# A change to a kernel

A Trainium2 kernel in Tile. Each change is traced through the code before it is run; then its result is given, and at the end why.

## The inputs

From the reference program:

~~~python
D_MODEL = 2048
BATCH = 1
SEQ = 256
DEPTH = 1
D_MIX = D_MODEL
ATTN_WIDTH = D_MIX // 2
SSM_WIDTH = D_MIX - ATTN_WIDTH
DIFF_HEAD_DIM = 64
N_DIFF_HEADS = ATTN_WIDTH // (2 * DIFF_HEAD_DIM)
SSM_GROUP = 16
N_SSM_GROUPS = SSM_WIDTH // SSM_GROUP
SSM_STATE = 64
D_FF = ((8 * D_MODEL) // 3 + 255) // 256 * 256
Q_BLOCK = 128
DT_MIN = 1e-3
DT_MAX = 1e-1
LN_EPS = 1e-5
RMS_EPS = 1e-5
DEEPNORM_ALPHA = (2 * DEPTH) ** 0.25
DEEPNORM_BETA = (8 * DEPTH) ** -0.25
FFN_RES_WEIGHT = 0.5
N_SUBLAYERS = 3
IN_COLS = 3 * ATTN_WIDTH + SSM_WIDTH
kernel_name = 'hymba_style_diffattn_s5_macaron_deepnorm_adaln'
~~~

The reference program's inputs, by name, type and shape:

~~~text
x: float32 [1, 256, 2048]
c: float32 [1, 2048]
w_cond: float32 [1, 2048, 18432]
b_cond: float32 [1, 18432]
ffn1_w1: float32 [1, 2048, 5632]
ffn1_w3: float32 [1, 2048, 5632]
ffn1_w2: float32 [1, 5632, 2048]
w_in: float32 [1, 2048, 4096]
lambda_q1: float32 [1, 64]
lambda_k1: float32 [1, 64]
lambda_q2: float32 [1, 64]
lambda_k2: float32 [1, 64]
subln_g: float32 [1, 128]
ssm_a_re: float32 [1, 64, 64]
ssm_a_im: float32 [1, 64, 64]
ssm_log_dt: float32 [1, 64]
ssm_b_re: float32 [1, 64, 64, 16]
ssm_b_im: float32 [1, 64, 64, 16]
ssm_c_re: float32 [1, 64, 16, 64]
ssm_c_im: float32 [1, 64, 16, 64]
ssm_d: float32 [1, 1024]
glu_w: float32 [1, 1024, 1024]
glu_b: float32 [1, 1024]
w_out: float32 [1, 2048, 2048]
ffn2_w1: float32 [1, 2048, 5632]
ffn2_w3: float32 [1, 2048, 5632]
ffn2_w2: float32 [1, 5632, 2048]
ln_g: float32 [1, 3, 2048]
ln_b: float32 [1, 3, 2048]
~~~

## The kernel

This version passes the check below. Parts that the changes do not touch are left out, as marked.

~~~python
import math
from contextlib import ExitStack
import numpy as np
import concourse.bass as bass
import concourse.tile as tile
from concourse import mybir
from concourse.masks import make_identity
F32 = mybir.dt.float32
F32R = mybir.dt.float32r
I32 = mybir.dt.int32
AF = mybir.ActivationFunctionType
ALU = mybir.AluOpType
AX = mybir.AxisListType
D = 2048
T = 256
F = 5632
NK = D // 128
# ... lines 18 to 27 left out
DL = 2
DP = 0
RAW = 4
AHEAD = 4
KEEP = ((20, 21, 22, 23), (16, 17, 18, 19))
NT1 = 24
NS = 16
GV_RING = 52
NT2 = 20
LIM = (3.0, 100.0, 100.0, 100.0)
GVM = (0.57, 0.68, 0.85, 0.4)
LAG = 8.0
S5_WAIT = 1.7
BG_AT = 70
GV_END = 256
GA = (20, 24)
UNITS = ([("p", 0, q) for q in range(4)] + [("g", 2, h) for h in range(2)] + [("p", 3, q) for q in range(4)]
         + [("g", 5, h) for h in range(2)] + [("p", 6, q) for q in range(4)] + [("g", 8, h) for h in range(2)])
AFF = (1, 70)
O_AT = (61, 69)
H_AT = 21
AV_AT = (57, 65)
S5_AT = 17
S5_STEP = 4
X_AT = (239, 240, 244, 250)
# ... lines 53 to 61 stand in the diff
    def __init__(self, engine):
        self.engine, self.ops = engine, []
    def __getattr__(self, name):
        def call(out, *a, **k):
            n = 1
            for d in out.shape[1:]:
                n *= d
            self.ops.append((max(0.18, 0.07 + n / 960.0), lambda: getattr(self.engine, name)(out, *a, **k)))
        return call
    def take(self):
        ops, self.ops = self.ops, []
        return ops
class Meter:
    FAST = ("tensor_copy", "tensor_scalar", "memset")
    def __init__(self, engine):
        self.engine, self.t = engine, 0.0
    def __getattr__(self, name):
        f = getattr(self.engine, name)
        def call(*a, **k):
            x = k["out"] if "out" in k else a[0]
            if name in ("matmul", "transpose"):
                n = x.shape[-1]
                self.t += (n + 32) / 2400.0 if name == "matmul" and a[1].dtype == F32R else max(n, 100) / 1170.0
            else:
                if name in ("tensor_reduce", "bn_stats"):
# ... lines 87 to 97 left out
def tile_layer(tc, A, out):
    nc = tc.nc
    V, S, PE, SP, GP = Meter(nc.vector), nc.scalar, Meter(nc.tensor), nc.sync, nc.gpsimd
    with ExitStack() as ctx:
# ... lines 102 to 105 left out
        dram = ctx.enter_context(tc.tile_pool(name="dram", bufs=1, space=bass.MemoryType.DRAM))
        psp = ctx.enter_context(tc.tile_pool(name="psp", bufs=8, space=bass.MemoryType.PSUM))
        ctx.enter_context(tc.manual_schedule())
        def psum():
            return psp.tile([128, 512], F32, tag="ps", name="ps")
        def slab(name, dt=F32):
            return sb.tile([128, D], dt, tag="slab", name=name, bufs=NSLAB)
        def small(shape, name, bufs=2, dt=F32, tag=None):
            return tmp.tile(shape, dt, tag=tag or name, name=name, bufs=bufs)
        def w1(shape, name):
            return small(shape, name, 5, tag="w1")
        def w2(shape, name):
            return small(shape, name, 3, tag="w2")
# ... lines 119 to 125 left out
        sc = sb.tile([128, D], F32, tag="sc", name="sc")
        SP.dma_start(sc[0:1, :], A["c"])
# ... lines 128 to 130 left out
        GP.memset(mask, 0.0)
        for c0 in (0, 256):
            GP.affine_select(out=mask[:, c0:c0 + 128], in_=mask[:, c0:c0 + 128], compare_op=ALU.is_ge, fill=NEG,
# ... lines 134 to 137 left out
        SP.dma_start(cst, A["cst"])
# ... lines 139 to 144 left out
        ones = w1([1, 128], "ones")
        V.memset(ones, 1.0)
        one = w1([1, 1], "one")
        S.activation(one, ones[:, 0:1], AF.Silu)
        scT = small([128, NK], "scT", 1)
        onesr = small([1, 128], "onesr", 5, F32R, tag="w1")
# ... lines 151 to 155 left out
        for h in range(2):
            x = sc[0:1, h * 1024:(h + 1) * 1024]
            S.copy(ch[h], x)
            V.tensor_tensor(cl[h], x, ch[h].bitcast(F32), op=ALU.subtract)
        S.activation(scT, cT, AF.Silu)
        for q in range(4):
            p, cs = psum(), slice(q % 2 * 512, q % 2 * 512 + 512)
# ... lines 163 to 166 left out
        growD = dram.tile([3, D], F32, tag="growD", name="growD")
        scrA = dram.tile([8, 128, 1024], F32, tag="scrA", name="scrA")
        scrB = dram.tile([8, 128, D], F32, tag="scrB", name="scrB")
        KD = dram.tile([8, 128, 128], F32, tag="KD", name="KD")
        sD = dram.tile([1024, 4, 64], F32, tag="sD", name="sD")
# ... lines 172 to 181 left out
        GS = {b: small([128, NK], f"gs{b}", 1) for b in (0, 3, 6)}
        BT = {b: small([128, NK], f"bt{b}", 1) for b in (0, 3, 6)}
        def gv_load(k):
            while gv_n["load"] < min(k, len(gv_order), gv_n["cap"]):
# ... lines 186 to 193 left out
                for h in range(2) if whole else (j % 2,):
                    x = t[:, h * 1024:(h + 1) * 1024] if whole else gvp.tile([128, 1024], F32, tag="gv", name="gv", bufs=GVB)
                    SP.dma_start(x, src[:, h * 1024:(h + 1) * 1024])
                    gv_tiles[gv_n["load"]] = t if whole else x
                    gv_n["load"] += 1
        def gv_step():
# ... lines 200 to 203 left out
            if j == 0:
                st["acc"] = small([128, NS], "acc")
# ... lines 206 to 224 left out
        def finish(u, acc, j0, j1):
            _, blk, i = u
            ks = slice(4 * i + j0, 4 * i + j1)
# ... lines 228 to 235 left out
            if blk:
                sub = blk // 3 - 1
                lb = small([128, 4], "lb")[:, 0:j1 - j0]
                V.tensor_tensor(lb, lnbT[:, sub, ks], gs, op=ALU.mult)
                V.tensor_tensor(gs, gs, lngT[:, sub, ks], op=ALU.mult)
# ... lines 241 to 245 left out
        def gv_end(u, acc):
# ... lines 247 to 250 left out
            sub, P = blk // 3, {}
            def total():
                P["g"] = g = small([128, 8], "gcol")
# ... lines 254 to 257 left out
            def turned():
                P["p"] = psum()[0:8, 0:128]
                PE.transpose(P["p"], P["g"], ident)
            def store():
                g = w1([8, 128], "grow")
                V.tensor_scalar(g, P.pop("p"), 1.0 if sub == 1 else 0.5, None, op0=ALU.mult)
                GP.dma_start(growD[sub:sub + 1, i * 1024:(i + 1) * 1024].rearrange("o (a b) -> (o a) b", b=128), g)
# ... lines 265 to 267 left out
            gv_later(DL + 4, turned)
            gv_later(DL + 5, store)
        def modulate(blk, q, j0=0, j1=4):
# ... lines 271 to 273 left out
            for k in range(4 * q + j0, 4 * q + j1):
                def go(k=k):
                    f, hi, lo = w1([128, T], "uf"), kx(st["U"][0], k), kx(st["U"][1], k)
                    S.activation(f, x[:, (k % 4) * T:(k % 4 + 1) * T], AF.Identity, scale=GS[blk][:, k:k + 1],
                                 bias=BT[blk][:, k:k + 1])
                    S.copy(hi, f)
                    late.append((lo, f, hi))
                if blk:
                    put(kx(st["U"][0], k), kx(st["U"][1], k), x[:, (k % 4) * T:(k % 4 + 1) * T],
# ... lines 283 to 291 left out
        def pay_late():
            while late:
                lo, f, hi = late.pop(0)
                V.tensor_tensor(lo, f, hi.bitcast(F32), op=ALU.subtract)
        pending = []
        def gv_later(n, f):
# ... lines 298 to 302 left out
            stream.later(n, go)
        def gv_until(*key):
            while key not in st:
# ... lines 306 to 339 left out
        def pslab(name, dt=F32):
            return st["ph"].tile([128, D], dt, tag="pslab", name=name)
        def vexp(V, o, x, take, n=NG):
# ... lines 343 to 345 left out
            V.tensor_scalar(k, k, MAGIC, None, op0=ALU.subtract)
# ... lines 347 to 356 left out
        def vsincos(V, so, co, x, take):
            k, r, z, a, b, s, c, e = (take() for _ in range(8))
            V.tensor_scalar(k, x, 2.0 / math.pi, MAGIC, op0=ALU.mult, op1=ALU.add)
            V.tensor_scalar(k, k, MAGIC, None, op0=ALU.subtract)
# ... lines 361 to 373 left out
            V.tensor_scalar(e, e, MAGIC, None, op0=ALU.subtract)
# ... lines 375 to 378 left out
            V.tensor_tensor(a, a, b, op=ALU.subtract)
# ... lines 380 to 386 left out
            V.tensor_tensor(co, co, e, op=ALU.subtract)
        def cmul(V, ore, oim, ar, ai, br, bi, t1, t2, conj_im=False):
            V.tensor_tensor(t1, ar, br, op=ALU.mult)
            V.tensor_tensor(t2, ai, bi, op=ALU.mult)
            V.tensor_tensor(ore, t1, t2, op=ALU.add if conj_im else ALU.subtract)
            V.tensor_tensor(t1, ar, bi, op=ALU.mult)
            V.tensor_tensor(t2, ai, br, op=ALU.mult)
            if conj_im:
                V.tensor_tensor(oim, t2, t1, op=ALU.subtract)
            else:
                V.tensor_tensor(oim, t1, t2, op=ALU.add)
        def s5_prep():
# ... lines 399 to 417 left out
            E.tensor_tensor(ki, ki, v, op=ALU.subtract)
# ... lines 419 to 440 left out
            def begin():
# ... lines 442 to 444 left out
                GP.memset(W["b"][:, 0:1024], 0.0)
                for x in W["f"]:
                    GP.memset(x[:, 0:1280], 0.0)
                W["dI"] = W["f"][0][:, 1280:1536].rearrange("p (b x) -> p b x", b=8)
                for g in range(4):
                    sl = slice(32 * g, 32 * g + 32)
# ... lines 451 to 454 left out
            def quarter(q):
                def load():
                    GP.dma_start(W["f"][1][:, 1280:1792].rearrange("p (k x) -> p k x", k=4),
                                 A["s5bc"][:, :, q * 128:(q + 1) * 128])
                return load
            def quarter_ops(q):
                g0 = 8 * q
                def go():
                    B = [v3(W["f"][1][:, 1280:1792], i) for i in range(4)]
# ... lines 464 to 478 left out
                    powers(w[:, :, 0:3], [w[:, r, 3] for r in range(2)], W["down"], ALU.subtract, ALU.add)
                    powers(c, (B[2], t[2]), W["up"], ALU.add, ALU.subtract)
                    bg5[0:0] = E.take()
                return go
            def pads(b, e):
                def go():
                    X = W["X"][b % 2].rearrange("p (r g j e h) -> p r g j e h", r=2, g=4, j=4, e=2)
                    Fv = W["f"][b % 2][:, 0:1280].rearrange("p (r g k e h) -> p r g k e h", r=2, g=4, k=5, e=2)
                    gs = slice(4 * (b % 2), 4 * (b % 2) + 4)
                    ps_ = slice(e * 64, e * 64 + 64)
                    for r in range(2):
                        src = W["a"][ps_, r * 512:(r + 1) * 512].rearrange("p (j g h) -> p g j h", j=4, h=16)
                        S.copy(X[ps_, r, :, :, e, :], src[:, gs])
                        src = W["a"][ps_, 1024 + r * 512:1024 + (r + 1) * 512].rearrange("p (j g h) -> p g j h",
                                                                                        j=4, h=16)
                        S.copy(Fv[ps_, r, :, 1:5, e, :], src[:, gs])
                        S.copy(Fv[ps_, r, :, 0, e, :], W["c0"][r][ps_, gs, :])
                return go
            def mats(b):
                def go():
                    X, Fb, est = W["X"][b % 2], W["f"][b % 2], W["est"]
                    for r in range(2):
# ... lines 501 to 504 left out
                        S.copy(est[:, r * 512:(r + 1) * 512], p)
# ... lines 506 to 514 left out
                    ks = small([128, 128], "ks", 2)
                    S.copy(ks, pk[:, 0:128])
                    GP.tensor_tensor(ks[:, 0:32], ks[:, 0:32], W["dI"][:, b, :], op=ALU.add)
                    GP.dma_start(KD[b], ks)
                return go
            def tables(hf):
                g0 = 16 * hf
                def go():
                    if hf == 0:
# ... lines 524 to 536 left out
                    for l, (q1, q2) in enumerate(W["q"]):
# ... lines 538 to 542 left out
                        E.tensor_tensor(z[:, 0], z[:, 0], t[:, 1], op=ALU.subtract)
                        E.tensor_tensor(z[:, 1], z[:, 1], t[:, 0], op=ALU.add)
                    def store():
                        d = scrB[4 * hf:4 * hf + 4, :, 1280:2048].rearrange("b p (r x) -> p b r x", r=3)
                        for r in range(3):
                            src = W["cs"][:, r * 1024:(r + 1) * 1024] if r < 2 else W["rt"][:, 0:1024]
                            GP.dma_start(d[:, :, r, :], src.rearrange("p (b x) -> p b x", b=4))
                        if hf == 1:
# ... lines 551 to 564 left out
        def lam_prep():
            lamv = w1([128, 4, 64], "lamv")
            SP.dma_start(lamv, A["lamv"].rearrange("(o a) b -> o a b", o=1).to_broadcast([128, 4, 64]))
            stream.later(6, lambda: lam_rest(lamv))
        def lam_rest(lamv):
            pr = w1([128, 2, 64], "lampr")
            V.tensor_tensor(pr, lamv[:, 0:4:2, :], lamv[:, 1:4:2, :], op=ALU.mult)
            sm, ex = small([128, 2], "lams", 1), small([128, 2], "lame", 1)
            V.tensor_reduce(sm, pr, axis=AX.X, op=ALU.add)
            vexp(V, ex, sm, cells(w1([128, 256], "lamc")), 2)
            V.tensor_tensor(lam, ex[:, 0:1], ex[:, 1:2], op=ALU.subtract)
            V.tensor_scalar(lam, lam, LAMBDA_INIT, None, op0=ALU.add)
        class Stream:
            def __init__(self):
                self.jobs, self.q, self.raws, self.parts = [], [], {}, {}
# ... lines 580 to 582 left out
            def later(self, n, f):
                self.due.setdefault(self.done + n, []).append(f)
            def add(self, jobs):
                self.q += jobs
            def load_to(self, k):
                while self.ld < min(k, len(self.q), self.limit):
                    t = ring.tile([128, CH], F32, tag="raw", name="raw", bufs=RAW)
                    src = self.q[self.ld].src
                    SP.dma_start(t if len(src.shape) == 2 else t.rearrange("p (a b) -> p a b", a=src.shape[1]), src)
                    self.raws[self.ld] = t
                    self.ld += 1
            def split_to(self, k, whole=True):
                while self.sp < min(k, len(self.q), self.limit):
# ... lines 596 to 603 left out
                    S.copy(hi, raw)
# ... lines 605 to 609 left out
            def pay(self):
                while self.owed:
                    lo, raw, hi = self.owed.pop(0)
                    V.tensor_tensor(lo, raw, hi.bitcast(F32), op=ALU.subtract)
# ... lines 614 to 640 left out
        stream = Stream()
        def pairs(name):
            return [slab(name + "h", F32R) for _ in range(2)], [slab(name + "l", F32R) for _ in range(2)]
        def kx(tiles, k, t0=0, t1=T):
            return tiles[k // 8][:, (k % 8) * T + t0:(k % 8) * T + t1]
        def put(hi, lo, src, scale, bias, on_act=0):
            f = w1([128, T], "uf")
            S.activation(f, src, AF.Identity, scale=scale, bias=bias)
            if on_act:
                S.copy(hi, f)
            else:
                V.tensor_copy(hi, f)
            V.tensor_tensor(lo, f, hi.bitcast(F32), op=ALU.subtract)
# ... lines 654 to 664 left out
        def form_b1(p, hi, lo, AH, AL, k0, t, first, last, c0=0, c1=512):
            ts = slice(t * 128, t * 128 + 128)
            p = p[:, 0:c1 - c0]
            for i in range(2):
                w = hi[:, i * 512 + c0:i * 512 + c1]
                PE.matmul(p, kx(AH, k0 + i, ts.start, ts.stop), w, start=first and i == 0, stop=False, skip_group_check=True)
                PE.matmul(p, kx(AL, k0 + i, ts.start, ts.stop), w, start=False, stop=False, skip_group_check=True)
            for i in range(2):
                PE.matmul(p, kx(AH, k0 + i, ts.start, ts.stop), lo[:, i * 512 + c0:i * 512 + c1],
# ... lines 674 to 681 left out
        def last_block(B, ops, db, sub):
            held = []
            def mk(k0, first, last, src, hold=True):
                def mm(hi, lo):
# ... lines 686 to 694 left out
                    ln_token(sub, 0)
# ... lines 696 to 702 left out
                    ln_token(sub, 1)
# ... lines 704 to 706 left out
            return w[:, h * CH:(h + 1) * CH]
        def newton(o, sd, hv, q):
            V.reciprocal(o, sd)
            if o.shape[-1] == 1:
                V.scalar_tensor_tensor(out=q, in0=o, scalar=hv, in1=o, op0=ALU.mult, op1=ALU.mult)
            else:
                V.tensor_tensor(q, o, o, op=ALU.mult)
                V.tensor_tensor(q, q, hv, op=ALU.mult)
            V.scalar_tensor_tensor(out=o, in0=q, scalar=1.5, in1=o, op0=ALU.add, op1=ALU.mult)
        def residual(t, db, p, c0=0, c1=512):
            cs = slice(db * 512 + c0, db * 512 + c1)
            Y = st["Y"][t]
            r = w2([128, 512], "r")[:, 0:c1 - c0]
            V.tensor_tensor(r, p[:, 0:c1 - c0], st["G"][:, cs], op=ALU.mult)
            V.tensor_tensor(Y[:, cs], r, Y[:, cs], op=ALU.add)
            for c in range(cs.start, cs.stop, 256):
                V.bn_stats(st["st"][t][:, c // 256, :], Y[:, c:c + 256])
        def ln_token(sub, t):
            Y = st["Y"][t]
            mv = small([128, 2], "mv")
            V.bn_aggr(mv, st["st"][t])
            ve, rs = small([128, 1], "ve"), small([128, 1], "rs")
            V.tensor_scalar(ve, mv[:, 1:2], EPS, None, op0=ALU.add)
            sd, hv = small([128, 1], "sd1"), small([128, 1], "hv")
# ... lines 731 to 750 stand in the diff
                    S.activation(Y[:, cs], Y[:, cs], AF.Identity, scale=rs, bias=nm)
                else:
                    V.tensor_scalar(Y[:, cs], Y[:, cs], mv[:, 0:1], rs, op0=ALU.subtract, op1=ALU.mult)
            for q in range(4):
                if q < NOW[t]:
                    normalise(q)
                else:
                    st["norm", q, t] = lambda q=q: normalise(q)
        def load_affine(sub, new, h):
            if h == 0:
                st["gb"] = new("gb"), new("bb")
            cs = slice(h * 1024, (h + 1) * 1024)
            for x, n in zip(st["gb"], ("lng", "lnb")):
                SP.dma_start(x[:, cs], A[n][sub:sub + 1, cs].to_broadcast([128, 1024]))
        def turn(ks, then, idle=(0, 0)):
            ps = {}
            for k2 in ks:
                for t in range(2):
                    st.pop(("norm", k2 // 2, t), lambda: None)()
            for t in range(2):
                for k2 in ks:
                    if t == 0:
                        ps[k2] = psum()
                    for i in range(2):
                        PE.transpose(ps[k2][:, i * 256 + t * 128:i * 256 + (t + 1) * 128],
                                     st["Y"][t][:, (2 * k2 + i) * 128:(2 * k2 + i + 1) * 128], ident)
                    if t == 1:
                        then(k2, ps[k2])
# ... lines 779 to 787 left out
        def turn_mod(blk):
            def then(k2, p):
                gv_until("ready", blk, k2 // 2)
                for i in range(2):
                    k = 2 * k2 + i
                    put(kx(st["U"][0], k), kx(st["U"][1], k), p[:, i * T:(i + 1) * T],
                        GS[blk][:, k:k + 1], BT[blk][:, k:k + 1], i)
            return then
        def affine(t, q, last):
            def go():
                gb, bb = st["gb"]
                cs = slice(q * 1024, (q + 1) * 1024)
                Y = st["X"][t][:, cs]
                V.tensor_tensor(Y, Y, gb[:, cs], op=ALU.mult)
                def add():
                    V.tensor_tensor(Y, Y, bb[:, cs], op=ALU.add)
                    if last:
                        st.pop("gb")
                stream.later(1, add)
            return go
        def new_stats():
            st["st"] = [small([128, 8, 6], f"st{t}", 1) for t in range(2)]
        def ffn(w13, wd, blk, passes, tiles, kept):
            jobs = []
            B = {}
            def mk_ko(i, b, m, kp):
# ... lines 814 to 821 left out
                    form_b(B["ko", b, m], hi, lo, *st["U"], 2 * kp, first and 2 * kp == k0, last and 2 * kp + 2 == k1)
                def post():
                    if keep or not last:
                        return
                    ps = B.pop(("ko", b, m))
                    if i == n and ("sum", b) not in B:
                        if m == 0:
                            B["s", b] = gated(ps)
                        else:
                            up_post(B.pop(("s", b)), ps, 4 * b)
                        return
                    if m == 0 and ("sum", b) not in B:
                        B["sum", b] = (pslab if b in ((1, 2) if blk else (3, 4)) else slab)("kosum")
                    a = [B["sum", b][:, (2 * m + t) * 512:(2 * m + t + 1) * 512] for t in range(2)]
                    for t in range(2):
                        if ("added", b, m) not in B:
                            S.copy(a[t], ps[t])
                        else:
                            V.tensor_tensor(a[t], ps[t], a[t], op=ALU.add)
                    B["added", b, m] = True
                    if i < n:
                        return
                    if m == 0:
                        B["a", b] = a
                        stream.later(1, lambda: gated(a, a))
# ... lines 847 to 853 stand in the diff
            def order(i):
                bs = [b for b in range(tiles // 4) if 4 * b not in kept]
                return bs if (len(passes) - 1 - i) % 2 == 0 else bs[::-1]
            def hold(b, s, ps):
                B["held", b] = [w2([128, 512], "sg") for _ in range(2)]
                for t in range(2):
                    V.tensor_tensor(B["held", b][t], s[t], ps[t], op=ALU.mult)
            def gated(ps, s=None):
                s = s or [w2([128, 512], "sg") for _ in range(2)]
# ... lines 863 to 873 stand in the diff
                    p = psum()
                    for j in range(2):
                        for t in range(2):
                            PE.transpose(p[:, j * T + t * 128:j * T + t * 128 + 128],
                                         s[t][:, (2 * i + j) * 128:(2 * i + j + 1) * 128], ident)
                    hh, hl = (kx(x, slot + 2 * i, 0, 2 * T) for x in st["H"])
# ... lines 880 to 886 stand in the diff
                        B["ps", m] = [psum(), psum()]
                    form_b(B["ps", m], hi, lo, *st["U"], 2 * kp, kp == 0, kp == 7)
                def post():
                    if m == 0:
                        B["s"] = gated(B.pop(("ps", 0)))
                    else:
                        up_post(B.pop("s"), B.pop(("ps", 1)), slot)
                return Job(mm, halves(w13[b, m, kp // 2], kp % 2), post if kp == 7 else None)
            def mk_down(pi, db, c, nch, f):
                def mm(hi, lo):
                    if c == 0:
                        B["pd"] = [psum(), (psum(), psum()) if pi == 2 and db == 3 else psum()]
                    form_b(B["pd"], hi, lo, *st["H"], c * 2, c == 0, c == nch - 1)
                def post():
                    cs = slice(db * 512, (db + 1) * 512)
                    if pi == 0 and db == 0:
                        st["Y"] = [slab("Y"), slab("Y")]
                    for t in range(2):
                        p, y = B["pd"][t], st["Y"][t][:, cs]
                        if pi == 0:
                            S.copy(y, p)
                        elif pi == 1:
                            V.tensor_tensor(y, p, y, op=ALU.add)
                        else:
# ... lines 911 to 917 left out
            def load_z(db):
                def go():
                    cs = slice(db * 512, (db + 1) * 512)
# ... lines 921 to 925 left out
                    if blk == 0:
                        for t in range(2):
                            SP.dma_start(st["X"][t][:, cs], A["x"][t * 128:(t + 1) * 128, cs])
                    GP.dma_start(st["G"][:, cs], growD[blk // 3:blk // 3 + 1, cs].to_broadcast([128, 512]))
                return go
            def z(db):
                def go():
                    cs = slice(db * 512, (db + 1) * 512)
                    def add():
                        for t in range(2):
                            y = st["Y"][t][:, cs]
# ... lines 937 to 940 left out
                    for t in range(2):
                        y = st["Y"][t][:, cs]
                        V.tensor_tensor(y, y, st["G"][:, cs], op=ALU.mult)
                    stream.later(1, add)
                return go
            tail = last_block(B, lambda: st["H"], 3, blk // 3)
            for i, (k0, k1) in enumerate(passes):
                n = len(jobs)
# ... lines 949 to 951 left out
                jobs += [mk_ko(i, b, m, kp) for kp in kps for b in bs[:c] for m in range(2)]
                jobs += [mk_ko(i, b, m, kp) for b in bs[c:] for m in range(2) for kp in kps]
                if i or blk:
                    jobs[n].pre.append(lambda k0=k0, k1=k1: [gv_until("ready", blk, q) for q in range(k0 // 4, k1 // 4)])
            for pi, (f0, nf) in enumerate(PIECES):
                n = len(jobs)
                for s in range(max(0, min(tiles - f0, nf)), nf, 4):
                    jobs += [mk_up((f0 + s) // 4, m, kp, s) for m in range(2) for kp in range(8)]
                if pi == 1:
                    for s in range(0, tiles - f0, 4):
                        b = 4 + s // 4
                        if 4 * b not in kept:
                            jobs[n].pre.append(lambda b=b, s=s: turn_up(B.pop(("held", b)), s, 0))
                            continue
                        jobs[n + s].post.append(lambda b=b: B.update({("s", b): gated(B.pop(("ko", b, 0)))}))
                        jobs[n + s + 1].post.append(
                            lambda b=b, s=s: up_post(B.pop(("s", b)), B.pop(("ko", b, 1)), s))
                for db in range(4):
                    for c in range(nf // 2):
                        jobs.append(mk_down(pi, db, c, nf // 2, f0 + 2 * c))
            for db in range(4):
                jobs[X_AT[db]].post.append(load_z(db))
                jobs[Z_AT[db]].post.append(z(db))
            return jobs
        def mixer():
            jobs = []
            M = {}
            def chain(*fs):
                def go(i=0):
                    if fs[i]:
                        fs[i]()
                    if i + 1 < len(fs):
                        stream.later(1, lambda: go(i + 1))
                return go
            def mk_s(t, hf):
# ... lines 987 to 993 stand in the diff
                            PE.matmul(p, w, kx(st["U"][0], 8 * hf + k), start=first and k == 0, stop=False,
                                      skip_group_check=True)
                            PE.matmul(p, w, kx(st["U"][1], 8 * hf + k), start=False, stop=False, skip_group_check=True)
                        for k in ks:
                            PE.matmul(p, lo[:, k * 128:(k + 1) * 128], kx(st["U"][0], 8 * hf + k), start=False,
                                      stop=hf == 1 and k == 7, skip_group_check=True)
                    if hf or t >= AHEAD:
                        some(p, hi, lo, range(8), hf == 0 and t % 2 == 0)
                        return
                    some(p, hi, lo, range(4), t % 2 == 0)
                    M.setdefault("held", []).append((p, hi, lo))
                    between(t)
                    if t == AHEAD - 1:
                        for i, x in enumerate(M.pop("held")):
# ... lines 1008 to 1018 stand in the diff
                            M["U4"] = slab("U4")
                        for i in range(4):
                            GP.dma_start(
                                M["U4"][32 * i:32 * i + 32, h * 1024:(h + 1) * 1024]
                                .rearrange("p (g c) -> p g c", c=64),
                                sD[h * 512:(h + 1) * 512, i, :].rearrange("(g p) c -> p g c", p=32))
                return Job(mm, halves(A["win_a"][t], hf), post if hf else None, hold=not hf and t < AHEAD - 1)
            def mk_qk(h, which, hf):
                def mm(hi, lo):
                    if hf == 0:
                        M["ps"] = psum()
                    form_a(M["ps"][:, 0:256], hi, lo, *st["U"], 8 * hf, hf == 0, hf == 1)
                def post():
                    if h == 0:
                        M[which] = slab(which)
                    S.copy(M[which][:, h * T:(h + 1) * T], M["ps"][:, 0:256])
                return Job(mm, halves(A["win_a"][8 + 2 * h + (which == "k")], hf), post if hf else None)
            def mk_v(db, c):
                def mm(hi, lo):
                    if c == 0:
                        M["pd"] = [psum(), psum()]
                    form_b(M["pd"], hi, lo, *st["U"], c * 2, c == 0, c == 7)
                def post():
                    if db == 0:
                        M["v"] = slab("v")
                    for t in range(2):
                        S.copy(M["v"][:, t * 1024 + db * 512:t * 1024 + (db + 1) * 512], M["pd"][t])
                return Job(mm, halves(A["win_v"][db, c // 2], c % 2), post if c == 7 else None)
            def s5_load(b):
                def go():
                    if b < 2:
                        M["e", b] = slab("s5e")
                        GP.memset(M["e", b][:, 1024:1536], 0.0)
                    e, m = M["e", b % 2], st["ph"].tile([128, D], F32, tag="s5m", name="s5m")
                    GP.dma_start(e[:, 0:1024], scrA[b])
                    GP.dma_start(m, scrB[b])
                    for j in range(4):
                        GP.dma_start(
# ... lines 1057 to 1060 left out
            def s5_batch(b):
                X = {}
# ... lines 1063 to 1078 left out
                def scan():
                    a, c = X["a"], X["c"]
                    V.tensor_tensor(a[:, 0, :], a[:, 0, :], c[:, 1, :], op=ALU.add)
                    V.tensor_tensor(a[:, 1, :], a[:, 1, :], c[:, 0, :], op=ALU.subtract)
# ... lines 1083 to 1085 left out
                def back():
# ... lines 1087 to 1091 left out
                    V.tensor_tensor(h[:, 0, :, 1:64], a[:, 0, :].rearrange("p (g c) -> p g c", c=64)[:, :, 0:63],
                                    d[:, 1, :].rearrange("p (g c) -> p g c", c=64)[:, :, 0:63], op=ALU.subtract)
                    V.tensor_tensor(h[:, 1, :, 1:64], a[:, 1, :].rearrange("p (g c) -> p g c", c=64)[:, :, 0:63],
                                    d[:, 0, :].rearrange("p (g c) -> p g c", c=64)[:, :, 0:63], op=ALU.add)
                def leave():
# ... lines 1097 to 1107 left out
                    y = w1([128, 4, 64], "y4")
                    S.copy(y, p[:, 0:256].rearrange("p (g c) -> p g c", c=64))
# ... lines 1110 to 1116 left out
            def load_y():
                M["g"] = st["ph"].tile([128, D], F32, tag="s5m", name="g")
                M["yt"] = st["ph"].tile([128, D], F32, tag="s5m", name="yt")
                for t in range(8):
                    GP.dma_start(M["yt"][:, t * T:(t + 1) * T], yD[t * 128:(t + 1) * 128].rearrange("p i c -> p (i c)"))
            def gelu(ts):
                def go():
                    for t in ts:
                        S.activation(M["g"][:, t * T:(t + 1) * T].rearrange("p (c i) -> p i c", i=4),
                                     M["yt"][:, t * T:(t + 1) * T].rearrange("p (i c) -> p i c", i=4),
                                     AF.Gelu_apprx_tanh)
                    if ts[-1] == 7:
                        M.pop("yt")
                return go
            def g_hi(i):
                def go():
                    if i == 0:
                        M["gh"], M["gl"] = [slab("gh", F32R)], [slab("gl", F32R)]
                    cs = slice(i * 1024, (i + 1) * 1024)
                    S.copy(M["gh"][0][:, cs], M["g"][:, cs])
                return go
            def g_lo(i):
                def go():
                    cs = slice(i * 1024, (i + 1) * 1024)
                    V.tensor_tensor(M["gl"][0][:, cs], M["g"][:, cs], M["gh"][0][:, cs].bitcast(F32), op=ALU.subtract)
                return go
            def head(h):
                X = {}
                parts = (slice(0, 128), slice(128, 384))
                def scores():
                    q, k = M["q"], M["k"]
                    X["p"] = []
                    for c in range(2):
                        p = psum()
                        rows = slice(64 * c, 64 * c + 64)
                        PE.matmul(p[:, 0:128], q[rows, h * T:h * T + 128], k[rows, h * T:h * T + 128],
                                  start=True, stop=True)
                        PE.matmul(p[:, 128:384], q[rows, h * T + 128:h * T + 256], k[rows, h * T:(h + 1) * T],
                                  start=True, stop=True)
                        X["p"].append(p)
                def top():
                    X["pr"] = pr = st["ph"].tile([128, 2, 384], F32, tag="pr", name="pr")
                    mx = small([128, 2, 2], "mx")
# ... lines 1160 to 1163 left out
                    X["nb"] = nb = small([128, 2, 2], "nb")
                    V.tensor_scalar(nb, mx, -0.125, None, op0=ALU.mult)
                def exps():
                    pr, nb = X["pr"], X["nb"]
                    X["sm"] = sm = small([128, 2, 2], "sm")
                    for c in range(2):
                        for t, cs in enumerate(parts):
                            S.activation(pr[:, c, cs], pr[:, c, cs], AF.Exp, scale=0.125, bias=nb[:, c, t:t + 1],
                                         accum_out=sm[:, c, t:t + 1])
                def inv():
                    X["ri"], X["nl"] = ri, nl = small([128, 2, 2], "ri"), small([128, 2], "nl")
                    V.reciprocal(ri, X["sm"])
                    V.tensor_scalar(nl, ri[:, 1, :], lam, -1.0, op0=ALU.mult, op1=ALU.mult)
                def scale():
# ... lines 1178 to 1185 left out
                def w_turn():
# ... lines 1187 to 1190 left out
                    S.copy(M["q"][:, h * T:(h + 1) * T], p[:, 0:256])
                    S.copy(M["k"][:, h * T:h * T + 128], p[:, 256:384])
                def av():
                    w = [M["q"][:, h * T:h * T + 128], M["q"][:, h * T + 128:(h + 1) * T], M["k"][:, h * T:h * T + 128]]
# ... lines 1195 to 1199 left out
                    if h == 0:
                        M["ssq"] = small([128, 16], "ssq", 1)
                    for t in range(2):
                        jk = w1([128, 128], "jk")
# ... lines 1204 to 1210 left out
                return chain(scores, top, exps, inv, scale, diff, None, w_turn), av
            def o_scale(h0, h1):
                n, X = 2 * (h1 - h0), {}
                def var():
                    X["ve"] = small([128, n], "ove")
                    V.tensor_scalar(X["ve"], M["ssq"][:, 2 * h0:2 * h1], 1.0 / 128.0, EPS, op0=ALU.mult, op1=ALU.add)
                def root():
                    X["sd"] = small([128, n], "osd")
                    S.activation(X["sd"], X["ve"], AF.Sqrt)
                def inv():
                    M["rs", h0] = small([128, n], "ors")
                    V.tensor_scalar(X["ve"], X["ve"], -0.5, None, op0=ALU.mult)
                    newton(M["rs", h0], X["sd"], X["ve"], small([128, n], "oq"))
                return var, root, inv
            def o_norm(h0, h1, base):
                def go():
                    rs = M["rs", base]
                    for h in range(h0, h1):
                        for t in range(2):
                            o = M["v"][:, t * 1024 + h * 128:t * 1024 + (h + 1) * 128]
                            V.tensor_scalar(o, o, rs[:, 2 * (h - base) + t:2 * (h - base) + t + 1], None, op0=ALU.mult)
# ... lines 1232 to 1245 left out
            def mk_glu(j):
                def mm(hi, lo):
                    M["ps"] = psum()
                    form_a(M["ps"][:, 0:256], hi, lo, M["gh"], M["gl"], 0, True, True)
                def post():
                    s, h = w1([128, T], "sg"), w1([128, T], "h")
# ... lines 1252 to 1254 left out
                    S.activation(s, M["ps"][:, 0:256], AF.Sigmoid, bias=glub[:, j:j + 1])
                    stream.later(1, lambda: V.tensor_tensor(h, s, M["g"][:, j * T:(j + 1) * T], op=ALU.mult))
                    stream.later(2, lambda: S.copy(hh, h))
                    stream.later(3, lambda: V.tensor_tensor(hl, h, hh.bitcast(F32), op=ALU.subtract))
                return Job(mm, halves(A["gluw"][j // 2], j % 2), post)
            order = (0, 1, 4, 5, 6, 7, 2, 3)
            M["n"] = 8
            tail = last_block(M, lambda: (M["AH"], M["AL"]), 3, 1)
            def mk_o(db, i):
                c = order[i]
                def mm(hi, lo):
                    if i == 0:
                        M["pd"] = [psum(), (psum(), psum()) if db == 3 else psum()]
                    form_b(M["pd"], hi, lo, M["AH"], M["AL"], c * 2, i == 0, i == 7)
                def post():
                    for t in range(2):
                        residual(t, db, M["pd"][t])
                src = halves(A["wout"][db, c // 2], c % 2)
                if db == 3 and i >= 4:
                    return tail(c * 2, False, i == 7, src)
                return Job(mm, src, post if i == 7 else None)
            def load_gate():
                gv_until("ready", 5)
                st["G"] = slab("G")
                GP.dma_start(st["G"], growD[1:2, :].to_broadcast([128, D]))
                st["Y"] = st.pop("X")
                for t in range(2):
                    S.mul(st["Y"][t], st["Y"][t], ALPHA)
            def start_U():
# ... lines 1284 to 1290 stand in the diff
            jobs += [mk_glu(j) for j in range(8)]
            jobs += [mk_o(db, c) for db in range(4) for c in range(8)]
            for b in range(8):
                if b < 2:
                    jobs[8 + b].pre.append(s5_load(b))
                jobs[S5_AT + S5_STEP * b].pre.append(s5_batch(b))
            e = S5_AT + S5_STEP * 7 + 6
            jobs[e].post.append(load_y)
            jobs[e + 2].post.append(chain(*(gelu(range(2 * i, 2 * i + 2)) for i in range(4)), g_hi(0), g_lo(0), g_hi(1), g_lo(1)))
            for h in range(NH):
                weigh, av = head(h)
                jobs[H_AT + 4 * h].pre.append(weigh)
                jobs[AV_AT[h // 4] + h % 4].pre.append(av)
            jobs[64].post.append(start_U)
            jobs[O_AT[0]].post.append(chain(*o_scale(0, 4), o_norm(0, 4, 0), None, o_turn(0, 2), o_turn(2, 4)))
            jobs[O_AT[1]].post.append(chain(*o_scale(4, 8), o_norm(4, 6, 4), o_norm(6, 8, 4), o_turn(4, 6), None, o_turn(6, 8)))
            jobs[76].post.append(load_gate)
            return jobs
        open_phase("ph0")
        fill, rest = s5_prep()
        parts = [ffn(A["f1w13"], A["f1w2"], 0, [(4 * q, 4 * q + 4) for q in range(4)], NT1, KEEP[0]), mixer(),
                 ffn(A["f2w13"], A["f2w2"], 6, [(0, 8), (8, 16)], NT2, KEEP[1])]
        for p in parts:
            stream.add(p)
        stream.firsts = (len(parts[0]), len(parts[0]) + len(parts[1]))
        st["U"] = pairs("U")
        xT = [slab("xT"), slab("xT")]
        def load_xT(q, j0=0, j1=4):
            st["xT", 0, q] = x = xT[q // 2][:, (q % 2) * 1024:(q % 2 + 1) * 1024]
            SP.dma_start(x[:, j0 * T:j1 * T].rearrange("p (k t) -> p k t", t=T), A["xT"][:, 4 * q + j0:4 * q + j1, :])
# ... lines 1321 to 1326 left out
        def affines(sub, new, j):
            for h in range(2):
                stream.later(j + 4 * h, lambda h=h: load_affine(sub, new, h))
                for t in range(2):
                    stream.later(j + 4 * h + 3 + 2 * t, affine(t, h, h and t))
# ... lines 1332 to 1382 left out
        st["X"] = st["Y"]
# ... lines 1384 to 1387 left out
        for i in range(4):
            stream.later(S_LATER + i, lambda i=i: turn((4 + i,), turn_mod(3)))
# ... lines 1390 to 1397 left out
        st["X"] = st["Y"]
        st["U"] = pairs("U")
        xT = slab("xT")
        def kept(k2, p):
            q = k2 // 2
            S.copy(xT[:, (k2 % 4) * 512:(k2 % 4 + 1) * 512], p)
# ... lines 1404 to 1408 left out
        stream.later(1, lambda: turn((2,), turn_mod(6)))
        stream.later(2, lambda: turn((3,), turn_mod(6)))
        for i in range(4):
            stream.later(3 + i, lambda i=i: turn((4 + i,), kept))
# ... lines 1413 to 1419 left out
        for h in range(2):
            stream.later(2 + 4 * h, lambda h=h: load_affine(2, slab, h))
        stream.run(24)
        stream.flush()
def layout(inp):
# ... lines 1425 to 1428 left out
    def blocks(w):
        return (w.reshape(-1, 4, 128, w.shape[1] // 512, 512).transpose(3, 0, 2, 1, 4)
                .reshape(w.shape[1] // 512, -1, 128, D))
    o["xT"] = x.T.reshape(NK, 128, T).transpose(1, 0, 2)
    o["c"] = a["c"]
    o["cT"] = a["c"][0].reshape(NK, 128).T
    o["w_cond"] = a["w_cond"][0].T.reshape(9 * NK, 128, D)
    o["wc0"] = a["w_cond"][0][:, 0:128].reshape(NK, 128, 128).transpose(1, 0, 2).reshape(128, D)
# ... lines 1437 to 1440 left out
    for i in (1, 2):
        o[f"f{i}w13"] = np.stack([blocks(a[f"ffn{i}_w{j}"][0]) for j in (1, 3)], 1)
        o[f"f{i}w2"] = (a[f"ffn{i}_w2"][0].reshape(NF // 4, 4, 128, 4, 512).transpose(3, 0, 2, 1, 4)
                        .reshape(4, NF // 4, 128, D))
# ... lines 1445 to 1448 left out
    o["win_a"] = np.concatenate([s, np.stack([q, k], 1).reshape(16, 128, NK, 128)]).reshape(24, 128, D)
    o["win_v"] = blocks(w[:, 2048:3072])
    o["gluw"] = cols(a["glu_w"][0]).reshape(4, 2, 128, 1024).transpose(0, 2, 1, 3).reshape(4, 128, D)
    o["wout"] = blocks(a["w_out"][0])
    o["glub"] = a["glu_b"][0].reshape(8, 128).T
# ... lines 1454 to 1462 left out
    o["s5d"] = a["ssm_d"][0].reshape(8, 128).T
# ... lines 1464 to 1466 left out
def kernel(**inputs):
# ... lines 1468 to 1473 left out
    out = nc.dram_tensor("out_0_dram", (T, D), F32, kind="ExternalOutput").ap()
# ... lines 1475 to 1477 left out
    return r.results[0]["out_0_dram"].reshape(1, T, D)
~~~

## The check

Each version is built for the chip and then run in the instruction-level simulator with its race detector on. The run must end, and the outputs must be finite and agree with the reference within bounds. A version can fail by a data race, a semaphore race, a deadlock, NaN or inf, wrong values, a read of memory that it has not written, or a refusal by the build. The simulator fills memory that was never written with NaN and refuses most reads of bytes that still belong to an earlier tile. Tile gives a tile its slot at its first write; tiles of one tag take their slots in the order in which the code first writes them, while other ready work may be reordered; a deadlock over slots is found when the kernel is built. The race detector takes semaphore waits and drains, with what follows from them, as order. Queue order serves between TensorE's matmuls and transposes, except in the row-tile case below; on another engine it does not order a compute instruction's write after an earlier compute instruction's read, whatever the distance. It also counts as data races, when nothing orders them, two engines on one PSUM bank and 32-partition quadrant, reads included; two matmuls from different row tiles of one tiling mode into one bank and quadrant; and two Pool instructions in which different Q7 cores both read or both write the same 16 partitions, the cores being counted from each operand's start partition. A wait on an engine's compute instruction covers its earlier compute instructions. Most reads of SBUF or PSUM bytes last written under another tensor's name are refused, padding included.

## Change 1, to the kernel above

~~~diff
--- before.py
+++ after.py
@@ -53,9 +53,11 @@
 Z_AT = (242, 246, 250, 254)
 NOW = (4, 1)
 QUIET = (6, 5)
-S_LATER = 3
+S_LATER = 2
 WARM = dict(opening=16, mixer=(11, 3), ffn=(12, 3))
 RW = (8, 3, 64)
+LAST = (((1024, 512, True), (1536, 512, True), (0, 1024, False)),
+        ((0, 512, True), (512, 512, False), (1024, 512, False), (1536, 256, False), (1792, 256, False)))
 MAGIC = 12582912.0
 NEG = -1.0e30
 class Later:
@@ -731,20 +733,27 @@
             S.activation(sd, ve, AF.Sqrt)
             V.tensor_scalar(hv, ve, -0.5, None, op0=ALU.mult)
             newton(rs, sd, hv, small([128, 1], "q1"))
+            if t == 0 or sub == 2:
+                nm = small([128, 1], "nm")
+                V.scalar_tensor_tensor(out=nm, in0=mv[:, 0:1], scalar=-1.0, in1=rs, op0=ALU.mult, op1=ALU.mult)
             if sub == 2:
                 gb, bb = st["gb"]
-                w = 512 if t else 1024
-                for c in range(0, D, w):
+                for c, w, pool in LAST[t]:
                     cs = slice(c, c + w)
-                    V.scalar_tensor_tensor(out=Y[:, cs], in0=Y[:, cs], scalar=mv[:, 0:1], in1=gb[:, cs],
-                                           op0=ALU.subtract, op1=ALU.mult)
-                    V.scalar_tensor_tensor(out=Y[:, cs], in0=Y[:, cs], scalar=rs, in1=bb[:, cs],
-                                           op0=ALU.mult, op1=ALU.add)
-                    SP.dma_start(out[t * 128:(t + 1) * 128, cs], Y[:, cs])
+                    E = GP if pool else V
+                    if pool:
+                        S.activation(Y[:, cs], Y[:, cs], AF.Identity, scale=rs, bias=nm)
+                        E.tensor_tensor(Y[:, cs], Y[:, cs], gb[:, cs], op=ALU.mult)
+                        E.tensor_tensor(Y[:, cs], Y[:, cs], bb[:, cs], op=ALU.add)
+                    else:
+                        E.scalar_tensor_tensor(out=Y[:, cs], in0=Y[:, cs], scalar=mv[:, 0:1], in1=gb[:, cs],
+                                               op0=ALU.subtract, op1=ALU.mult)
+                        E.scalar_tensor_tensor(out=Y[:, cs], in0=Y[:, cs], scalar=rs, in1=bb[:, cs],
+                                               op0=ALU.mult, op1=ALU.add)
+                for c, w, pool in sorted(LAST[t], key=lambda x: x[2] and not t):
+                    cs = slice(c, c + w)
+                    (S if pool and t else SP).dma_start(out[t * 128:(t + 1) * 128, cs], Y[:, cs])
                 return
-            if t == 0:
-                nm = small([128, 1], "nm")
-                V.scalar_tensor_tensor(out=nm, in0=mv[:, 0:1], scalar=-1.0, in1=rs, op0=ALU.mult, op1=ALU.mult)
             def normalise(q):
                 cs = slice(q * 512, (q + 1) * 512)
                 if t == 0:
@@ -847,7 +856,7 @@
                         return
                     s = B.pop(("a", b))
                     if b < 4:
-                        stream.later(1, lambda: up_post(s, a, 4 * b))
+                        stream.later(1, lambda: up_post(s, a, 4 * b, 2 if b < 3 else 1))
                     else:
                         stream.later(1, lambda: hold(b, s, a))
                 return Job(mm, halves(w13[b, m, kp // 2], kp % 2), post if 2 * kp + 2 == k1 else None)
@@ -863,11 +872,11 @@
                 for t in range(2):
                     S.activation(s[t], ps[t], AF.Silu)
                 return s
-            def up_post(s, ps, slot):
+            def up_post(s, ps, slot, step=1):
                 for t in range(2):
                     V.tensor_tensor(s[t], s[t], ps[t], op=ALU.mult)
-                turn_up(s, slot)
-            def turn_up(s, slot, n=2):
+                turn_up(s, slot, 2, step)
+            def turn_up(s, slot, n=2, step=1):
                 if slot == 0:
                     st["H"] = pairs("H")
                 def turned(i):
@@ -880,7 +889,7 @@
                     S.copy(hh, p)
                     V.tensor_tensor(hl, p, hh.bitcast(F32), op=ALU.subtract)
                 stream.later(n, lambda: turned(0))
-                stream.later(n + 1, lambda: turned(1))
+                stream.later(n + step, lambda: turned(1))
             def mk_up(b, m, kp, slot):
                 def mm(hi, lo):
                     if kp == 0:
@@ -987,7 +996,7 @@
                 def mm(hi, lo):
                     if hf == 0 and t % 2 == 0:
                         M["ps", t // 2] = psum()
-                    M["pt"] = p = M["ps", t // 2][:, (t % 2) * T:(t % 2 + 1) * T]
+                    p = M["ps", t // 2][:, (t % 2) * T:(t % 2 + 1) * T]
                     def some(p, hi, lo, ks, first):
                         for k in ks:
                             w = hi[:, k * 128:(k + 1) * 128]
@@ -1008,11 +1017,13 @@
                             some(*x, range(4, 8), False)
                             stream.split_to(stream.done + 2 + i)
                 def post():
-                    s = w1([128, 4, 64], "sT")
-                    S.copy(s, M["pt"].rearrange("p (c i) -> p i c", i=4))
-                    if t % 2:
-                        M.pop(("ps", t // 2))
-                    S.dma_start(sD[t * 128:(t + 1) * 128], s)
+                    if t % 2 == 0:
+                        return
+                    p = M.pop(("ps", t // 2))
+                    for i in range(2):
+                        s = w1([128, 4, 64], "sT")
+                        S.copy(s, p[:, i * T:(i + 1) * T].rearrange("p (c i) -> p i c", i=4))
+                        S.dma_start(sD[(t - 1 + i) * 128:(t + i) * 128], s)
                     if t % 4 == 3:
                         h = t // 4
                         if h == 0:
@@ -1284,7 +1295,8 @@
                 st.pop("U")
             g08 = small([128, 1], "g08", 1)
             V.tensor_scalar(g08, sublng, 1.0 - LAMBDA_INIT, None, op0=ALU.mult)
-            jobs += [mk_s(t, hf) for hf in range(2) for t in range(8)]
+            jobs += [mk_s(t, hf) for ts, hf in (((0, 1, 2, 3, 4, 5), 0), ((0, 1, 2, 3), 1), ((6, 7), 0), ((4, 5, 6, 7), 1))
+                     for t in ts]
             for h in range(NH):
                 jobs += [mk_qk(h, w, hf) for w in "qk" for hf in range(2)]
             jobs += [mk_v(db, c) for db in range(2) for c in range(8)]
~~~

### Trace

1. The hunks, in order.
 - `S_LATER` 3 to 2: the four `turn((4 + i,), turn_mod(3))` calls run one job earlier. They touch `U`, `Y` and a `ps` bank each.
 - `LAST`: a new table of column chunks.
 - `ln_token`: for `sub == 2`, `nm` is now made for both t. Some chunks go ACT then Pool, the rest stay on Vector, and the stores move to a second loop.
 - `up_post`/`turn_up`: a `step` of 2 for b < 3 delays `turned(1)` by one job. It touches the `kosum` slabs, `H` and a `ps` bank.
 - `mk_s`: `M["pt"]` goes. `post` acts on odd t only and stores two `sT` tiles (tag `w1`, bufs 5).
 - Mixer job order: hf 0 of t 0-5, hf 1 of t 0-3, hf 0 of 6-7, hf 1 of 4-7. There are still 16 jobs.

2. Is every `U` column written before an hf 1 matmul reads it? hf 1 reads `kx(st["U"][0], 8 * hf + k)`, k 8 to 15, filled by k2 4 to 7. `later` files under `self.due[self.done + n]`. Counted from the mixer's start, the turns fall at offsets 2, 3, 4, 5; they were at 3 to 6. The first hf 1 job has moved from index 8 to index 6. If offset n runs after n jobs have completed, k2 = 7 is emitted before job 5, and job 6 is the first reader. Even if it ran one job later it would still precede job 6. `turn` calls `then` directly at t == 1, and `put` emits both `hi` and `lo` in that call, with no deferral in the printed part. The writes precede the read in trace order, and Tile adds the waits. The loop that drains `due` is left out, but the margin covers one job either way. Closed.

3. Could the earlier turns meet the affine, which rewrites `st["X"]` (the same tiles as `Y`)? With j = 1, `affine(t, 0, ...)` falls at offsets 4 and 6 on columns 0-1023, and `affine(t, 1, ...)` at 8 and 10 on columns 1024-2047. k2 4 to 7 reads columns 1024-2047 at offsets 2 to 5, before 8. The move widens this gap.

4. Are the PSUM groups right in the new order? A pair of t shares a bank. `first` is `hf == 0 and t % 2 == 0` with k == 0, so the even t clears the whole bank's bits, and the odd t, without start, overwrites where bits are clear. This is the first idiom of the Trainium skill's PSUM page: `first_mm` only on the first group, disjoint columns. Pair (4,5) opens at jobs 4, 5 and pair (6,7) at jobs 10, 11, the even t first each time. hf 1 has no start and adds. Held t 0-3 stay the first four jobs, so `AHEAD` and `held` work as before. Nothing else opens a group in these banks.

5. Bank count and keys. `M["ps", 0..2]` live through job 6; the odd `post` pops pair 0 at t = 1 (job 7) and pair 1 at t = 3 (job 9). `M["ps", 3]` is created at job 10. At most three pair banks are live, where four were. The keys exist for jobs 12 to 15: pairs 2 and 3. No lookup fails.

6. Values in the new `post`. For t = 1: i = 0 reads columns 0-255 and stores `sD[0:128]`; i = 1 reads columns 256-511 and stores `sD[128:256]`. For t = 7: `sD[768:896]` and `sD[896:1024]`. All eight blocks are stored once. The rearrangement is unchanged. At t = 3 blocks 0-3 are stored before the `U4` load of `sD[0:512]`; at t = 7 likewise for the upper half. The two `w1` tiles are each copied and then sent in order, so neither waits on a later instruction. Reading after both halves are complete also leaves PE no pending write to that bank.

7. Slab order: `U4` is now first written at job 9's post instead of job 11's. `e0` and `e1` come in the pres of jobs 8 and 9, so the order e0, e1, U4 is the same. But `gb`/`bb` end at offset 11, so can the slots run out? `NSLAB` and the pool of `gb` are left out. If they are slabs, the named tiles at job 9 are U 4, X 2, gb/bb 2, e 2, U4 1, eleven. Later, with `q`, `k` added and gb/bb gone, the kernel holds U 4, X 2, e 2, U4 1 and two more, eleven. The printed tiles give no new peak.

8. `step = 2`. Operands `s` are the `kosum` slab halves (`gated(a, a)`), not `w2` tiles, so the three-deep `w2` tag is not stretched. For b, `up_post` is at +1 after the last ko job, `turned(0)` at +3, `turned(1)` at +5 instead of +4. Is slot 4b+2 of `H` written before `mk_down` reads it? The last pass takes b ascending, and b = 3 keeps step 1. Even if blocks finish two jobs apart, b = 0 ends six jobs before b = 3, so slots 2, 3 are ready before down begins. b = 2's slots 10, 11 are written by about +3 into the downs, and c = 5 is the reader. Closed.

9. Does the longer-lived `kosum` block `H`? The second `H` tiles are first written at b = 2's `turned(0)`, at +7 relative to b = 0's end in the tightest order; b = 0's `turned(1)` is at +5. Two `turned` calls may land in one job, but each emits its transposes, copy and subtraction before the next asks for a bank.

10. `ln_token`, sub 2. t = 0 covers 1024-1535, 1536-2047, 0-1023; t = 1 covers 0-511, 512-1023, 1024-1535, 1536-1791, 1792-2047. Both are complete. Pool chunk: `Y*rs + nm` with nm = -mean·rs, then times `gb`, plus `bb`, equal to the old formula. `E.tensor_tensor` on Pool has SBUF operands only, which the skill allows; PSUM is not touched. `E` is local. `nm` is written before the activation; tag `nm` has two slots, its older readers are emitted earlier.

11. Orders in that tail: the ACT write, two Pool in-place ops and the store on one chunk are tracked dependencies. Both Pool ops start at partition 0, so each core meets only its own partitions. Vector chunks are disjoint columns. `sorted` puts t = 0's Pool stores last; with t = 1 the key is False throughout. `S.dma_start` on the ACT queue is legal HWDGE. Every store follows its chunk's last write.

12. Forecast: no fault found. The riskiest access is hf 1's read of `U` at job 6 in the new order; it is closed by the direct `then(k2, ps[k2])` at offset 5. Residual doubt is slab slots and left-out stream lines. A pass is expected.

Verdict before the run: it passes the check (chance of passing: 84 in 100).

### Result

The version passed the check. It also gave the right result on a Trainium2 chip.

## Why change 1 passed

A near version read memory that it had not written, or went out of bounds:

~~~text
RuntimeError: Attempt to read data for sbuf tensor Uh_6780 (id: 1094) accessed memory that's potentially conflicting with
  - Hl_5439 (line 114, 
~~~

From that version to this one:

~~~diff
--- before.py
+++ after.py
@@ -54,5 +54,5 @@
 NOW = (4, 1)
 QUIET = (6, 5)
-S_LATER = 3
+S_LATER = 2
 WARM = dict(opening=16, mixer=(11, 3), ffn=(12, 3))
 RW = (8, 3, 64)
~~~

The easiest place to break is the start of the mixer. The new job order, `((0, 1, 2, 3, 4, 5), 0), ((0, 1, 2, 3), 1)`, moves the first hf 1 job from index 8 to index 6. That job's matmuls read `kx(st["U"][0], 8 * hf + k)` with k from 0 to 7, so chunks 8 to 15, that is, the whole second `Uh` tile. The four calls `stream.later(S_LATER + i, lambda i=i: turn((4 + i,), turn_mod(3)))` fill it.

`S_LATER = 2` puts them at offsets 2 to 5, and `then(k2, ps[k2])` calls `put` at once, so `hi` and `lo` are written before job 6 reads.

The near version differs in that constant alone. With 3 the offsets are 3 to 6. Its message refuses a read of `Uh_6780` on bytes that conflict with `Hl_5439`: part of the tile still held the earlier FFN's `H`. The late part is likely k = 14 and 15, from k2 = 7 at offset 6; the message does not name the columns. So offset 6 evidently falls behind the reads of job 6, and offset 5 is the last one that serves.

The deciding rule is the check's refusal of bytes that belong to an earlier tile. Program order in the code decides it: no wait can cover a write traced after its reader.

The trace in hindsight. Step 2 decided it: offsets 2 to 5 against a first reader at job 6, with both timings of the drain tried. The near run tells which timing is the likely one. If offset n ran after n jobs, offset 6 would still precede job 6 and the near version would have passed; so the later timing is likely, and no job of slack is left.

The drain of `due` is left out, as step 2 said. Step 3 took j = 1 from a call that is not printed, and step 7 took the pool of `gb` as a supposition. The pass settles the slab doubt of steps 7 and 12 for this version.

To carry over. When jobs are reordered so that a reader moves earlier, recount the offset of each deferred write that fills its tile against the reader's new index, under the latest timing that the deferral may have.
